# A change to a kernel

A Trainium2 kernel in raw Bass. Each change is traced through the code before it is run; then its result is given, and at the end why.

## The inputs

From the reference program:

~~~python
D_MODEL = 1024
BATCH = 1
SEQ = 512
DEPTH = 2
DEC_BATCH = 8
DEC_SEQ = 8
PAST_LEN = 2048
PAGE_SIZE = 128
D_MIX = D_MODEL
RET_HEADS = 4
RET_DK = D_MIX // 2 // RET_HEADS
RET_DV = RET_DK
RET_WIDTH = RET_HEADS * RET_DV
RET_CHUNK = 128
MLA_HEADS = 4
MLA_NOPE = 128
MLA_ROPE = 64
MLA_DV = (D_MIX - RET_WIDTH) // MLA_HEADS
MLA_WIDTH = MLA_HEADS * MLA_DV
Q_RANK = 384
KV_RANK = 256
MLA_SCALE = (MLA_NOPE + MLA_ROPE) ** -0.5
ATTN_BLOCK = 128
ROPE_BASE = 10000.0
EPS = 1e-6
GN_EPS = 1e-5
NEG_INF = -1e30
IN_COLS = 2 * RET_HEADS * RET_DK + 2 * RET_WIDTH + Q_RANK + KV_RANK + MLA_ROPE + MLA_WIDTH
kernel_name = "hymba_retention_mla_decode_step"
_drawn_inputs = setup_inputs
def setup_inputs(seed: int = 0) -> dict:
    key = jax.random.key(seed)
    ks = jax.random.split(key, 24)
    f32 = jnp.float32
    n_pages = PAST_LEN // PAGE_SIZE
    n_used = DEC_BATCH * n_pages
    n_pool = n_used + n_used // 4
    def nrm(k, shape, scale):
        return jax.random.normal(k, shape, f32) * scale
    def gain(k, n):
        return 1.0 + 0.02 * jax.random.normal(k, (DEPTH, n), f32)
    page_table = jax.random.permutation(ks[0], n_pool)[:n_used].reshape(DEC_BATCH, n_pages).astype(jnp.int32)
    return {
        "x_prompt": nrm(ks[1], (BATCH, SEQ, D_MODEL), 1.0),
        "x_sample": nrm(ks[2], (DEC_BATCH, DEC_SEQ, D_MODEL), 1.0),
        "cache_ckv": nrm(ks[3], (DEPTH, n_pool, PAGE_SIZE, KV_RANK), 1.0),
        "cache_kpe": nrm(ks[4], (DEPTH, n_pool, PAGE_SIZE, MLA_ROPE), 1.0),
        "state_ret": nrm(ks[5], (DEPTH, DEC_BATCH, RET_HEADS, RET_DK, RET_DV), 0.5),
        "page_table": page_table,
        "norm_w": gain(ks[6], D_MODEL),
        "w_in": nrm(ks[7], (DEPTH, D_MODEL, IN_COLS), D_MODEL ** -0.5),
        "q_a_norm_w": gain(ks[8], Q_RANK),
        "w_qb": nrm(ks[9], (DEPTH, Q_RANK, MLA_HEADS * (MLA_NOPE + MLA_ROPE)), Q_RANK ** -0.5),
        "qn_w": gain(ks[10], MLA_NOPE),
        "qp_w": gain(ks[11], MLA_ROPE),
        "kv_a_norm_w": gain(ks[12], KV_RANK),
        "kp_w": gain(ks[13], MLA_ROPE),
        "w_kb": nrm(ks[14], (DEPTH, KV_RANK, MLA_HEADS * MLA_NOPE), KV_RANK ** -0.5),
        "kn_w": gain(ks[15], MLA_NOPE),
        "w_vb": nrm(ks[16], (DEPTH, KV_RANK, MLA_HEADS * MLA_DV), KV_RANK ** -0.5),
        "ret_gn_w": gain(ks[17], RET_WIDTH),
        "w_out": nrm(ks[18], (DEPTH, D_MIX, D_MODEL), D_MIX ** -0.5),
    }
def setup_inputs(seed=0):
    import zlib
    import numpy as np
    out = dict(_drawn_inputs(seed))
    spreads = {}
    factors = {'cache_ckv': 2.788,
     'cache_kpe': 5.388,
     'q_a_norm_w': 8.0,
     'qn_w': 8.0,
     'qp_w': 8.0,
     'kv_a_norm_w': 2.865,
     'kp_w': 2.754,
     'kn_w': 8.0,
     'ret_gn_w': 4.887}
    for name, (base, spread) in spreads.items():
        noise = np.random.default_rng([zlib.crc32(name.encode()), seed]).standard_normal(out[name].shape)
        drawn = base * np.exp(spread * noise) if base else spread * noise
        out[name] = __import__('jax').numpy.asarray(drawn.astype(out[name].dtype))
    for name, factor in factors.items():
        out[name] = (out[name] * factor).astype(out[name].dtype)
    return out
~~~

## The kernel

This version passes the check below. Parts that the changes do not touch are left out, as marked.

~~~python
import numpy as np
import concourse.bass as bass
from concourse import mybir
from concourse.alu_op_type import AluOpType as ALU
FP32 = mybir.dt.float32
FP32R = mybir.dt.float32r
INT32 = mybir.dt.int32
ACT = mybir.ActivationFunctionType
AX = mybir.AxisListType
P = 128
DEPTH, D, SEQ = 2, 1024, 512
NB, NT = 8, 8
PAGE, NPAGE, POOL = 128, 16, 160
H, DK = 4, 128
ROPE, QR, KVR = 64, 384, 256
TILES = SEQ // P + 1
S_TILE = TILES - 1
ST = NB * NT
TOK = SEQ + ST
DC = D // P
KC = KVR // P
QC = QR // P
HW = H * DK
# ... lines 24 to 28 left out
COLS = C_GA + HW
NG = 8
GW = COLS // NG
# ... lines 32 to 35 left out
HALF = NPAGE // 2
QUARTERS = 4
QPAGES = NPAGE // QUARTERS
KT = NPAGE + 1
HQ = H * NT
# ... lines 41 to 43 left out
def constants():
# ... lines 45 to 53 left out
    place = np.stack([p, p % NT], 1).astype(np.float64) + 1.0
# ... lines 55 to 63 left out
    step_mask = np.zeros((P, ST))
# ... lines 65 to 67 left out
    own = np.zeros((P, NB))
# ... lines 69 to 73 left out
    at, place_of, cols = 0, {}, []
# ... lines 75 to 81 left out
def build(nc, x_prompt, x_sample, cache_ckv, cache_kpe, state_ret, page_table, norm_w, w_in, q_a_norm_w,
# ... lines 83 to 85 left out
    def place(name, shape, dt=FP32, at=base):
        n = 4 * int(np.prod(shape[1:]))
        tensor = nc.alloc_sbuf_tensor_at(name, shape, dt, offset=at[0])
        at[0] += (n + 31) // 32 * 32
        return tensor
# ... lines 91 to 95 left out
    ident, ones, neg_half = const_view("ident"), const_view("ones"), const_view("neg_half")
# ... lines 97 to 104 left out
    wqb = place("wqb", [P, QC, H * (DK + ROPE)])
    wkb = place("wkb", [P, KC, HW])
    wq_hi = place("wq_hi", [P, KC, HQ + HW + HQ], FP32R)
    wq_lo = place("wq_lo", [P, KC, HQ + HW + HQ], FP32R)
    wvb = place("wvb", [P, KC, HW])
    pages = place("pages", [1, NB * NPAGE], INT32)
    stat = place("stat", [P, 64])
    rstat = place("rstat", [P, 64])
    pool_tmp = place("pool_tmp", [P, 64])
    A0 = base[0]
    at = [A0]
# ... lines 116 to 121 stand in the diff
    at = [A0]
    qt32 = place("qt32", [P, KC, NB, H, NT], FP32, at)
    qt_hi = place("qt_hi", [P, KC, NB, H, NT], FP32R, at)
    qt_lo = place("qt_lo", [P, KC, NB, H, NT], FP32R, at)
    qp_s = place("qp_s", [P, NB, 2, H, NT], FP32, at)
    s_new = place("s_new", [P, NB, H, NT], FP32, at)
    olat = place("olat", [P, KC, H, ST], FP32, at)
    c_new = place("c_new", [P, KVR], FP32, at)
    D0 = at[0]
    V = place("V", [P, TILES - 1, HW], FP32, at)
    knT = place("knT", [P, H, SEQ], FP32, at)
    qnT = place("qnT", [P, H, TOK], FP32, at)
    qpT = place("qpT", [ROPE, H, TOK], FP32, at)
    kpeT = place("kpeT", [ROPE, TOK], FP32, at)
    E0 = at[0]
    cT = place("cT", [P, KC, TOK], FP32, at)
    kpe = place("kpe", [P, TILES, ROPE], FP32, at)
    kpe_t = place("kpe_t", [P, 2, TILES, ROPE], FP32, at)
    gate = place("gate", [P, 2, 2 * HW], FP32, at)
    squares = place("squares", [P, TILES, KVR], FP32, at)
    qlT = place("qlT", [P, 2, QC, P], FP32, at)
    sq = place("sq", [P, 2, H, DK + ROPE], FP32, at)
    qn = place("qn", [P, H, DK], FP32, at)
    qp = place("qp", [P, 3, H, ROPE], FP32, at)
    kn = place("kn", [P, H, DK], FP32, at)
# ... lines 147 to 196 stand in the diff
        s = nc.alloc_semaphore(name)
        if per_layer:
            layer_sems.append(s)
# ... lines 200 to 205 left out
    norm_in, wsmall_in, xold_in, s0_in, wout0_in = (sem(n) for n in
        ("norm_w_in", "wsmall_in", "xold_in", "s0_in", "wout0_in"))
# ... lines 208 to 210 left out
    out_done, x_out = sem("out_done"), sem("x_out", False)
# ... lines 212 to 214 left out
    w_hi_ok, w_lo_ok, z_in_psum, z_kept = (sem(n) for n in
# ... lines 216 to 226 left out
    rope2, rope_mix, roped, r_turned, r_kept, a_ps, a_ok, o_ps, kvs_ps, s_ok, r_mean, r_rs, r_norm, y_ret = (
# ... lines 228 to 231 left out
    qs_ps, qs_kept, vm_ok, up_ps, up_ok, up_scaled = (sem(n) for n in
        ("step_read_in_psum", "step_read_kept", "step_v_masked", "step_update_in_psum",
         "step_state_added", "step_state_scaled"))
    sc_ps, sc_max, p_ok, pT_ps, pT_kept, po_ps, po_ok = (sem(n) for n in
# ... lines 236 to 249 left out
    OUTS = 9
# ... lines 251 to 266 left out
    def _(sp):
# ... lines 268 to 271 left out
        def spread(dst, src, l, n, done):
            row = src[l:l + 1, :] if isinstance(l, int) else src[bass.ds(l, 1), :]
            sp.dma_start(dst, row.to_broadcast((P, n))).then_inc(done, 16)
        def load_norm(l):
            spread(norm_b[:, :], norm_w, l, D, norm_in)
        def load_w_in(l):
            for k in range(4):
                sp.dma_start(raw[:, k, :, :], w_in_t[l][:, 2 * k:2 * k + 2, 0:GW]).then_inc(raw_in[k], 16)
# ... lines 280 to 307 left out
        with sp.Fori(0, DEPTH) as L:
            def layer(ap):
                return ap[L]
            with sp.Fori(1, NG) as g:
                for k in range(4):
                    sp.wait_ge(w_lo_ok, g * 4 + (k - 3))
                    sp.dma_start(raw[:, k, :, :],
                                 layer(w_in_t)[:, 2 * k:2 * k + 2, bass.ds(g * GW, GW)]).then_inc(raw_in[k], 16)
            sp.wait_ge(lat_ok, TILES)
            sp.wait_ge(kpe_ok, 1)
            sp.dma_start(ckv_p[bass.ds(L, 1), 0, :, :].rearrange("l (t p) k -> p (l t) k", p=P),
                           z[:, 0:S_TILE, C_C:C_C + KVR]).then_inc(out_done, 16)
            sp.dma_start(kpe_p[bass.ds(L, 1), 0, :, :].rearrange("l (t p) k -> p (l t) k", p=P),
                           kpe[:, 0:S_TILE, :]).then_inc(out_done, 16)
            sp.dma_start(ckv_s[bass.ds(L, 1), :, :, :].rearrange("l b t k -> (l b t) k"),
                           zc(S_TILE, C_C, KVR)).then_inc(out_done, 16)
            sp.dma_start(kpe_s[bass.ds(L, 1), :, :, :].rearrange("l b t k -> (l b t) k"),
                           kpe[0:ST, S_TILE, :]).then_inc(out_done, 16)
            sp.wait_ge(stage, 4 * 2)
            for h in range(H):
                sp.dma_start(S0[:, h, :, :], state_ret[bass.ds(L, 1), :, h, :, :]
                             .rearrange("l b k e -> k (l b) e")).then_inc(s0_in, 16)
            sp.wait_ge(s_ok, S_TILE)
            sp.dma_start(ret_p[bass.ds(L, 1), 0, :, :, :].rearrange("l h k e -> k (l h) e"),
                           S[:, (S_TILE - 1) % 2, :, :]).then_inc(out_done, 16)
            sp.wait_ge(up_scaled, H)
            for h in range(H):
                sp.dma_start(ret_s[bass.ds(L, 1), :, h, :, :].rearrange("l b k e -> k (l b) e"),
                               S0[:, h, :, :]).then_inc(out_done, 16)
            def load_page(seq, b, n):
                v = sp.value_load(pages[0:1, seq * NPAGE + n:seq * NPAGE + n + 1] if isinstance(seq, int)
                                  else pages[0:1, bass.ds(seq * NPAGE + n, 1)], min_val=0, max_val=POOL - 1)
                return sp.snap(v + L * POOL)
            ckv_rows = cache_ckv.rearrange("l n p k -> (l n) p k")
            kpe_rows = cache_kpe.rearrange("l n p k -> (l n) p k")
            def load_seq(seq, b, wait):
                for k in range(QUARTERS):
                    numbers = [load_page(seq, b, k * QPAGES + n) for n in range(QPAGES)]
# ... lines 346 to 357 stand in the diff
            sp.dma_start(z[:, 0:S_TILE, 0:D], yp_t).then_inc(xold_in, 16)
            sp.dma_start(z[0:ST, S_TILE, 0:D], ys_t).then_inc(xold_in, 16)
            for k in range(4):
                sp.dma_start(wout0[:, k, :, :], layer(w_out_t)[:, 2 * k:2 * k + 2, 0:N0]).then_inc(wout0_in, 16)
            with sp.Fori(1, NB // 2) as i:
                load_seq(i * 2, 0, i * 2 - 2)
                load_seq(i * 2 + 1, 1, i * 2 - 1)
            sp.wait_ge(stage, 4 * 4)
            for g in range(1, 3):
                for k in range(4):
                    if g == 2:
                        sp.wait_ge(w_lo_ok, 4 * (NG + g - 1) + k + 1)
# ... lines 370 to 375 left out
            for k in range(4):
                sp.wait_ge(w_lo_ok, 4 * (NG + 2) + k + 1)
            load_w_in(nxt)
            for g in range(3):
                cols = slice(OG[g], OG[g + 1])
                sp.wait_ge(x_new, (g + 1) * TILES)
                sp.dma_start(yp_t[:, :, cols], z[:, 0:S_TILE, cols]).then_inc(x_out, 16)
                sp.dma_start(ys_t[:, cols], z[0:ST, S_TILE, cols]).then_inc(x_out, 16)
            sp.wait_ge(out_done, 16 * OUTS)
            sp.wait_ge(norm_in, 16 * 2)
            sp.wait_ge(wsmall_in, 16 * 2 * SMALL)
            for k in range(4):
                sp.wait_ge(raw_in[k], 16 * (NG + 3))
# ... lines 389 to 402 left out
    def _(pe):
# ... lines 404 to 425 left out
        with pe.Fori(0, DEPTH) as L:
# ... lines 427 to 437 left out
            def group(g, par, first):
                pe.wait_ge(w_lo_ok, g * 4 + 4)
                for t in range(TILES):
                    tile_product(g, par, t, first)
            def first_product(t):
                if t == 0:
                    pe.wait_ge(w_lo_ok, 4)
# ... lines 445 to 540 left out
            def ret_turn(t):
# ... lines 542 to 545 left out
                for k in range(2 * H):
                    m = pe.transpose(ps[:, k // H, (k % H) * P:(k % H) * P + n], qk[0:n, t % 2, k, :],
                                     ident[0:n, 0:n])
                m.then_inc(r_turned, 1)
            def ret_scores(t):
                n = rows(t)
# ... lines 552 to 572 stand in the diff
                    pe.wait_ge(s_ok, t)
                for h in range(H):
                    o = ps[0:n, 3, h * DK:(h + 1) * DK]
                    m = pe.matmul(o, am[0:n, h, 0:n], zc(t, C_V + h * DK, DK), start=True, stop=t == 0)
                    if t == S_TILE:
                        m = pe.matmul(o, oT[:, h, :], ident, start=False, stop=True)
                    elif t >= 1:
                        m = pe.matmul(o, qkT[:, h, 0:n], S[:, (t - 1) % 2, h, :], start=False, stop=True)
# ... lines 581 to 610 stand in the diff
                pe.wait_ge(p_ok, n + 1)
                if n >= 1:
                    pe.wait_ge(pT_kept, n)
                for j in range(i + 1):
                    m = pe.transpose(ps[:, 6, j * P:(j + 1) * P], pr[:, j * P:(j + 1) * P], ident)
                m.then_inc(pT_ps, 1)
            def attend(n):
                i, h = divmod(n, H)
                pe.wait_ge(pT_kept, n + 1)
                if n >= 1:
                    pe.wait_ge(po_ok, n)
# ... lines 622 to 634 left out
            for t in range(S_TILE):
                ret_scores(t)
                attn_step(4 * t)
                ret_out(t)
                attn_step(4 * t + 1)
                attn_step(4 * t + 2)
# ... lines 641 to 648 stand in the diff
                if q % (QPAGES // 2) == 0:
                    pe.wait_ge(page_in[QUARTERS * b + q // (QPAGES // 2)], use * (2 * QPAGES * 16))
                if not first:
                    pe.wait_ge(c_lo_ok, n)
# ... lines 653 to 663 stand in the diff
                if q == 0:
                    pe.wait_ge(qs_ok, seq + 1)
                pe.wait_ge(c_lo_ok, n + 1)
# ... lines 667 to 677 left out
            def pair_rotary(n, seq, b, q, first):
# ... lines 679 to 682 left out
                pe.matmul(ps[:, 6, 0:2 * HQ], kpT[:, par, :],
                          qp_s[:, bass.ds(seq, 1), :, :, :].rearrange("p b j h q -> p (b j h q)"),
                          start=True, stop=True).then_inc(rp_ps, 1)
            O_MT, O_MB, O_PV, O_DEN, O_T = 0, P, P + HQ, P + HQ + KVR, P + HQ + KVR + 1
            def tail_max_turn(s):
                pe.wait_ge(m1_ok, s + 1)
                pe.transpose(ps[0:HQ, 7, O_MT:O_MT + P], m1[:, :], ident).then_inc(m1_turned, 1)
            def tail_max_spread(s):
                pe.wait_ge(m2_ok, s + 1)
                pe.matmul(ps[:, 7, O_MB:O_MB + HQ], ones[0:HQ, :], mdiag[:, :], start=True, stop=True)\
                    .then_inc(mb_ps, 1)
            def tail_attend(s, b):
# ... lines 695 to 701 stand in the diff
                        m.then_inc(pv_ps, 1)
                m.then_inc(pv_all, 1)
            def tail_den(s):
# ... lines 705 to 707 left out
            def tail_turn(s):
                pe.wait_ge(on_ok, s + 1)
                for c in range(KC):
                    o = P + HQ + KVR + 16 + c * HQ
                    m = pe.matmul(ps[:, 7, o:o + HQ], on_s[:, c * P:(c + 1) * P], ident[0:HQ, 0:HQ],
# ... lines 713 to 752 left out
            def out_product(g, t):
                n, n_cols = rows(t), OG[g + 1] - OG[g]
                if t == 0:
                    pe.wait_ge(w_lo_ok, 4 * NG + 4 * (g + 1))
# ... lines 757 to 773 left out
    def _(act):
        def keep_hi(t, turned, kept, scale):
            n = rows(t)
            for half in range(2):
                u = 2 * t + half
                act.wait_ge(turned, u + 1)
                act.activation(hT_hi[:, 4 * half:4 * half + 4, t * P:t * P + n],
                               ps[:, 5 + u % 3, :].rearrange("p (c n) -> p c n", c=4)[:, :, 0:n],
                               ACT.Copy, scale=scale).then_inc(kept, 1)
        act.wait_ge(const_in, 32)
        act.wait_ge(cleared, 1)
        with act.Fori(0, DEPTH) as L:
# ... lines 786 to 790 left out
            def split(g, par, first):
                for k in range(4):
# ... lines 793 to 795 left out
                    act.activation(w_hi[:, par, 2 * k:2 * k + 2, :], raw[:, k, :, :], ACT.Copy).then_inc(w_hi_ok, 1)
# ... lines 797 to 810 left out
            act.activation(wq_hi[:, :, HQ:HQ + HW], wkb[:, :, :], ACT.Copy).then_inc(wkb_hi_ok, 1)
# ... lines 812 to 819 left out
            act.activation(wkbT[:, :, :].rearrange("p h (c k) -> p (h c k)", c=KC),
                           ps[:, 6:8, :].rearrange("p b n -> p (b n)"), ACT.Copy).then_inc(wkbT_kept, 1)
# ... lines 822 to 830 left out
            def post_a(t):
# ... lines 832 to 835 left out
                act.activation(qlT[:, t % 2, :, 0:n],
                               ps[:, 0, 0:QC * P].rearrange("p (c n) -> p c n", c=QC)[:, :, 0:n],
                               ACT.Copy).then_inc(lat_kept, 1)
                act.activation(kpeT[:, t * P:t * P + n], ps[0:ROPE, 0, QC * P:QC * P + n], ACT.Copy)\
                    .then_inc(lat_kept, 1)
                act.activation(cT[:, :, t * P:t * P + n],
                               ps[:, 1, 0:KC * P].rearrange("p (c n) -> p c n", c=KC)[:, :, 0:n],
                               ACT.Copy).then_inc(lat_kept, 1)
# ... lines 844 to 851 left out
                if t < S_TILE:
                    act.activation(V[:, t, :], ps[:, 7, :], ACT.Copy).then_inc(v_kept, 1)
            def post_b(t):
                n = rows(t)
                act.wait_ge(q_turned, t + 1)
                act.activation(qnT[:, :, t * P:t * P + n],
                               ps[:, 4, :].rearrange("p (h n) -> p h n", h=H)[:, :, 0:n],
                               ACT.Copy, scale=qkn_w[:, 0:1]).then_inc(q_kept, 1)
# ... lines 860 to 868 left out
                else:
# ... lines 870 to 872 left out
                    act.activation(knT[:, :, t * P:(t + 1) * P],
                                   ps[:, 4, :].rearrange("p (h n) -> p h n", h=H), ACT.Copy).then_inc(k_kept, 1)
# ... lines 875 to 880 left out
            for c in range(KC):
                act.activation(qt32[:, c, :, :, :].rearrange("p b h q -> p h b q"),
                               ps[:, 0, c * H * ST:(c + 1) * H * ST].rearrange("p (h b q) -> p h b q", h=H, b=NB),
                               ACT.Copy).then_inc(absorb_kept, 1)
# ... lines 885 to 889 left out
            def ret_keep(t):
# ... lines 891 to 894 left out
                act.activation(qkT[:, :, 0:n], ps[:, 0:2, :].rearrange("p b (h n) -> p (b h) n", h=H)[:, :, 0:n],
                               ACT.Copy).then_inc(r_kept, 1)
            def attn_step(n):
                i = n // H
# ... lines 899 to 905 stand in the diff
                    act.wait_ge(po_ps, n)
                act.activation(prT[:, 0:(i + 1) * P], ps[:, 6, 0:(i + 1) * P], ACT.Copy).then_inc(pT_kept, 1)
            ret_keep(0)
            for t in range(S_TILE):
                attn_step(4 * t)
                attn_step(4 * t + 1)
                attn_step(4 * t + 2)
# ... lines 913 to 919 stand in the diff
                    .then_inc(up_scaled, 1)
            stage_end(act, 2)
            def keep_pair(n, q, first):
# ... lines 923 to 926 left out
                act.activation(cT_hi[:, par, :, :].rearrange("p a n -> p (a n)"), ps[:, 0, :], ACT.Copy)\
                    .then_inc(c_hi_ok, 1)
                act.wait_ge(kp_turned, n + 1)
                act.activation(kpT[:, par, :], ps[:, 5, 0:P], ACT.Copy).then_inc(kpT_ok, 1)
            def square_pair(n, seq, b, q, first):
# ... lines 932 to 934 left out
                for j in range(2):
# ... lines 936 to 939 left out
                    act.activation(nope[:, b, 2 * q + j, :], src, ACT.Copy).then_inc(kk_kept, 1)
                act.wait_ge(rp_ps, n + 1)
                act.activation(rot[:, b, 2 * q:2 * q + 2, :].rearrange("p n c -> p (n c)"), ps[:, 6, 0:2 * HQ],
                               ACT.Copy).then_inc(rp_kept, 1)
            def tail_exp(s, b):
                act.wait_ge(sh_ok, s + 1)
                act.activation(Pr[:, b, :, :], Ssc[:, b, :, :], ACT.Exp, scale=SCALE).then_inc(pr_ok, 1)
# ... lines 947 to 963 left out
            stage_end(act, 3)
            def split_out(g):
                n = OG[g + 1] - OG[g]
# ... lines 967 to 972 stand in the diff
                        act.wait_ge(raw_in[k], 16 * (NG + g))
                    act.activation(w_hi[:, g % 2, 2 * k:2 * k + 2, 0:n],
                                   raw[:, k, :, 0:n] if g else wout0[:, k, :, :], ACT.Copy).then_inc(w_hi_ok, 1)
# ... lines 976 to 982 left out
    def _(dve):
        def keep_lo(t, turned, hi, kept, scale):
            n = rows(t)
            for half in range(2):
# ... lines 987 to 990 left out
                dve.scalar_tensor_tensor(
                    out=hT_lo[dst], in0=ps[:, 5 + u % 3, :].rearrange("p (c n) -> p c n", c=4)[:, :, 0:n],
                    scalar=scale, in1=hT_hi[dst].bitcast(FP32), op0=ALU.mult, op1=ALU.subtract).then_inc(kept, 1)
# ... lines 994 to 998 left out
        with dve.Fori(0, DEPTH) as L:
            dve.wait_ge(norm_in, 16)
            def norm(t):
                n = rows(t)
                dve.wait_ge(x_rs, t + 1)
                dve.scalar_tensor_tensor(out=zc(t, H0, D), in0=zc(t, 0, D), scalar=rstat[0:n, t:t + 1],
                                         in1=norm_b[0:n, :], op0=ALU.mult, op1=ALU.mult).then_inc(x_normed, 1)
            def split(g, par):
                for k in range(4):
                    dve.wait_ge(w_hi_ok, 4 * g + k + 1)
                    dve.tensor_tensor(w_lo[:, par, 2 * k:2 * k + 2, :], raw[:, k, :, :],
                                      w_hi[:, par, 2 * k:2 * k + 2, :].bitcast(FP32), ALU.subtract)\
                        .then_inc(w_lo_ok, 1)
            def keep_z(g):
                for t in range(TILES):
# ... lines 1014 to 1016 left out
                    dve.tensor_scalar(dst, ps[0:n, t, 0:GW], 1.0, None, ALU.mult).then_inc(z_kept, 1)
# ... lines 1018 to 1034 left out
            dve.tensor_tensor(qkn_w[:, :], qk_w[:, 0:1], qk_w[:, 1:2], ALU.mult).then_inc(qkn_ok, 1)
# ... lines 1036 to 1046 left out
            half = ROPE // 2
# ... lines 1048 to 1066 left out
            def post_q(t):
# ... lines 1068 to 1075 left out
                dve.tensor_reduce(stat[0:n, 32:36], sq[0:n, 1, 0:4, 0:DK], AX.X, ALU.add).then_inc(k_ss, 1)
# ... lines 1077 to 1106 left out
                dve.tensor_tensor(kn[:, :, :], ps[:, 6, :].rearrange("p (h k) -> p h k", h=H),
                                  rstat[:, 32:36].rearrange("p (h o) -> p h o", o=1).to_broadcast((P, H, DK)),
                                  ALU.mult).then_inc(k_ok, 1)
            def gates(t):
# ... lines 1111 to 1116 left out
                dve.tensor_tensor(zc(t, C_GR, HW), zc(t, C_GR, HW), gn_b[0:n, :], ALU.mult).then_inc(gate_ok, 1)
# ... lines 1118 to 1137 left out
            def rope_qk(t):
                n = rows(t)
                if t >= 2:
                    dve.wait_ge(kvs_ps, t - 1)
# ... lines 1142 to 1151 left out
            def ret_mask(t):
# ... lines 1153 to 1157 left out
                dve.tensor_tensor(am[0:n, :, 0:n],
                                  ps[0:n, 2, :].rearrange("p (h n) -> p h n", h=H)[:, :, 0:n],
                                  mask.rearrange("p (o n) -> p o n", o=1).to_broadcast((n, H, n)),
                                  ALU.mult).then_inc(a_ok, 1)
            def ret_state(t):
# ... lines 1163 to 1167 left out
                for h in range(H):
                    dve.bn_aggr(mv[0:n, h, :], bn[0:n, h, :])
                dve.drain()
                dve.sem_inc(r_mean, 1)
# ... lines 1172 to 1178 stand in the diff
                    else:
                        dve.tensor_tensor(new, kv, S[:, (t - 1) % 2, :, :], ALU.add)
                        dve.drain()
                        dve.tensor_tensor(new, new, dec, ALU.mult).then_inc(s_ok, 1)
            def ret_norm(t):
# ... lines 1184 to 1187 left out
                for h in range(H):
                    m = dve.tensor_scalar(on[0:n, h * DK:(h + 1) * DK], ps[0:n, 3, h * DK:(h + 1) * DK],
                                      mv[0:n, h, 0:1], rstat[0:n, 40 + h:41 + h], ALU.subtract, ALU.mult)
                m.then_inc(r_norm, 1)
# ... lines 1192 to 1201 stand in the diff
                i, h = divmod(n, H)
                dve.wait_ge(po_ps, n + 1)
                dve.reciprocal(mx[:, n, 3:4], mx[:, n, 2:3])
                dve.drain()
                y = z[:, i, C_GA + h * DK:C_GA + (h + 1) * DK]
                dve.scalar_tensor_tensor(out=y, in0=ps[:, 7, 0:DK], scalar=mx[:, n, 3:4], in1=y,
                                         op0=ALU.mult, op1=ALU.mult).then_inc(po_ok, 1)
            NBLK = H * S_TILE
            def attn_step(n):
                if n + 1 < NBLK:
# ... lines 1212 to 1216 left out
            for t in range(S_TILE):
                ret_mask(t)
                attn_step(4 * t)
                ret_state(t)
                attn_step(4 * t + 1)
                rope_qk(t + 1)
# ... lines 1223 to 1236 stand in the diff
            def keep_pair(n, q, first):
                par = q % 2
                dve.wait_ge(c_hi_ok, n + 1)
# ... lines 1240 to 1242 left out
            def beside_w(seq, b):
                c0 = b * (HQ + HW)
                for dst, src in ((wq_hi, qt_hi), (wq_lo, qt_lo)):
                    m = dve.tensor_copy(dst[:, :, c0:c0 + HQ],
                                        src[:, :, bass.ds(seq, 1), :, :].rearrange("p c b h q -> p c (b h q)")
                                        .bitcast(FP32))
                m.then_inc(qs_ok, 1)
            def sum_pair(n, b, q):
# ... lines 1251 to 1253 left out
                dve.tensor_reduce(kss[:, hs, 2 * k:2 * k + 2, :],
                                  ksq[:, q % 2, :, c0:c0 + HW].rearrange("p j (h k) -> p j h k", h=H),
                                  AX.X, ALU.add).then_inc(kk_ss, 1)
            def half_scores(s, b, hs):
                dve.wait_ge(rp_kept, s * PAIRS + (hs + 1) * (PAIRS // 2))
                dve.wait_ge(kk_rs, s * PAIRS + (hs + 1) * (PAIRS // 2))
                half = slice(hs * HALF, (hs + 1) * HALF)
# ... lines 1261 to 1265 left out
                dve.tensor_tensor(Ssc[:, b, half, :], rot[:, b, half, :], Tn[:, :, :], ALU.add).then_inc(ds_ok, 1)
# ... lines 1267 to 1273 left out
            def tail_diag(s):
# ... lines 1275 to 1277 left out
                dve.tensor_scalar(mdiag[:, :], ident[0:HQ, 0:HQ], m2[:, 0:1], None, ALU.mult).then_inc(m2_ok, 1)
            def tail_shift(s, b):
                dve.wait_ge(mb_ps, s + 1)
                dve.tensor_tensor(Ssc[:, b, :, :], Ssc[:, b, :, :],
                                  ps[:, 7, P:P + HQ].rearrange("p (o c) -> p o c", o=1)
                                  .to_broadcast((P, KT, HQ)), ALU.subtract).then_inc(sh_ok, 1)
# ... lines 1284 to 1343 left out
            def split_out(g):
                n = OG[g + 1] - OG[g]
                for k in range(4):
                    dve.wait_ge(w_hi_ok, 4 * (NG + g) + k + 1)
                    dve.tensor_tensor(w_lo[:, g % 2, 2 * k:2 * k + 2, 0:n],
                                      raw[:, k, :, 0:n] if g else wout0[:, k, :, :],
                                      w_hi[:, g % 2, 2 * k:2 * k + 2, 0:n].bitcast(FP32), ALU.subtract)\
                        .then_inc(w_lo_ok, 1)
# ... lines 1352 to 1356 left out
            for g in range(3):
# ... lines 1358 to 1360 left out
                for t in range(TILES):
# ... lines 1362 to 1364 left out
                    dve.tensor_tensor(x, ps[0:n, t, 0:n_cols], x, ALU.add).then_inc(x_new, 1)
            layer_end(dve, "vector")
    @block.gpsimd
    def _(pool):
# ... lines 1369 to 1380 left out
        with pool.Fori(0, DEPTH) as L:
# ... lines 1382 to 1401 left out
            pool.wait_ge(out_done, 16 * 4)
            stage_end(pool, 1)
            def rope_sin(t):
# ... lines 1405 to 1409 left out
                pool.tensor_tensor(t2[0:n, :, :, :].rearrange("p h a k -> p (h a) k"), src,
                                   tab.to_broadcast((n, 4 * H, DK // 2)), ALU.mult).then_inc(rope2, 1)
            def decay_qk(t):
# ... lines 1413 to 1416 left out
                pool.tensor_tensor(qk[0:n, t % 2, :, :], qk[0:n, t % 2, :, :], dec.to_broadcast((n, 2 * H, DK)),
                                   ALU.mult).then_inc(roped, 1)
            def ret_root(t):
                n = rows(t)
                pool.wait_ge(r_mean, t + 1)
                if t >= 1:
                    pool.wait_ge(r_norm, t)
                inv_root(rstat[0:n, 40:44], mv[0:n, :, 1], pool_tmp[0:n, 40:44], 4, 1.0, GN_EPS, r_rs, n)
            def ret_y(t):
                n = rows(t)
                pool.wait_ge(r_norm, t + 1)
                pool.tensor_tensor(zc(t, C_GR, HW), zc(t, C_GR, HW), on[0:n, :], ALU.mult).then_inc(y_ret, 1)
            rope_sin(0)
            decay_qk(0)
# ... lines 1431 to 1448 stand in the diff
            def spread_col(ap):
                return ap.rearrange("p (a b) -> p a b", a=1).to_broadcast((P, 2, H))
            def pair_norms(n, s, q, first):
# ... lines 1452 to 1455 left out
                pool.tensor_tensor(tmp, kss[:, hs, c, :], spread_col(key_mean[:, 0:1]), ALU.mult)
                pool.drain()
                pool.tensor_tensor(tmp, tmp, spread_col(key_mean[:, 1:2]), ALU.add)
# ... lines 1459 to 1491 left out
~~~

## The check

Each version is built for the chip and then run in the instruction-level simulator with its race detector on. The run must end, and the outputs must be finite and agree with the reference within bounds. A version can fail by a data race, a semaphore race, a deadlock, NaN or inf, wrong values, a read of memory that it has not written, or a refusal by the build. The simulator fills memory that was never written with NaN and refuses most reads of bytes that still belong to an earlier tile. The race detector takes semaphore waits and drains, with what follows from them, as order. Queue order serves between TensorE's matmuls and transposes, except in the row-tile case below; on another engine it does not order a compute instruction's write after an earlier compute instruction's read, whatever the distance. It also counts as data races, when nothing orders them, two engines on one PSUM bank and 32-partition quadrant, reads included; two matmuls from different row tiles of one tiling mode into one bank and quadrant; and two Pool instructions in which different Q7 cores both read or both write the same 16 partitions, the cores being counted from each operand's start partition. A wait on an engine's compute instruction covers its earlier compute instructions. Most reads of SBUF or PSUM bytes last written under another tensor's name are refused, padding included.

## Change 1, to the kernel above

~~~diff
--- before.py
+++ after.py
@@ -116,6 +116,7 @@
     hT_hi = place("hT_hi", [P, DC, TOK], FP32R, at)
     hT_lo = place("hT_lo", [P, DC, TOK], FP32R, at)
     raw = place("raw", [P, 4, 2, GW], FP32, at)
+    W_HI1 = at[0] + 4 * DC * GW
     w_hi = place("w_hi", [P, 2, DC, GW], FP32R, at)
     w_lo = place("w_lo", [P, 2, DC, GW], FP32R, at)
     assert at[0] <= nc.sbuf_usable_end, at[0]
@@ -147,50 +148,59 @@
     wkbT = place("wkbT", [P, H, KVR], FP32, at)
     assert at[0] <= nc.sbuf_usable_end, at[0]
     at = [E0]
+    T1 = at[0]
     t1 = place("t1", [P, 2 * H, 2, DK // 2], FP32, at)
     t2 = place("t2", [P, 2 * H, 2, DK // 2], FP32, at)
-    qk = place("qk", [P, 2, 2 * H, DK], FP32, at)
     qkT = place("qkT", [P, 2 * H, P], FP32, at)
     am = place("am", [P, H, P], FP32, at)
     S = place("S", [P, 2, H, DK], FP32, at)
-    S0 = place("S0", [P, H, NB, DK], FP32, at)
     V0 = at[0]
-    vm = place("vm", [P, NB, DK], FP32, at)
+    vm = [nc.alloc_sbuf_tensor_at("vm0", [P, NB, DK], FP32, offset=T1), place("vm1", [P, NB, DK], FP32, at)]
     oT = place("oT", [P, H, ST], FP32, at)
     on = place("on", [P, HW], FP32, at)
     bn = place("bn", [P, H, 6], FP32, at)
     mv = place("mv", [P, H, 2], FP32, at)
     assert at[0] <= nc.sbuf_usable_end, at[0]
     mx = place("mx", [P, 16, 4], FP32, at)
-    assert at[0] <= nc.sbuf_usable_end, at[0]
+    END = nc.sbuf_usable_end // 64 * 64
+    S0_AT = END - 4 * H * NB * DK
+    QK_AT = S0_AT - 2 * 4 * 2 * HW
+    assert at[0] <= QK_AT, (at[0], QK_AT)
+    S0 = nc.alloc_sbuf_tensor_at("S0", [P, H, NB, DK], FP32, offset=S0_AT)
+    qk = nc.alloc_sbuf_tensor_at("qk", [P, 2, 2 * H, DK], FP32, offset=QK_AT)
     at = [V0]
     pr = place("pr", [P, SEQ], FP32, at)
     prT = place("prT", [P, SEQ], FP32, at)
     at = [D0]
-    ckv = place("ckv", [P, 2, NPAGE, KVR], FP32, at)
-    kp = place("kp", [P, 2, NPAGE, ROPE], FP32, at)
+    KP_AT = S0_AT - 4 * NPAGE * ROPE
+    assert KP_AT >= QK_AT + 4 * 2 * HW and NPAGE * KVR <= H * NB * DK
+    ckv = [nc.alloc_sbuf_tensor_at("ckv0", [P, NPAGE, KVR], FP32, offset=S0_AT),
+           place("ckv1", [P, NPAGE, KVR], FP32, at)]
+    kp = [nc.alloc_sbuf_tensor_at("kp0", [P, NPAGE, ROPE], FP32, offset=KP_AT),
+          place("kp1", [P, NPAGE, ROPE], FP32, at)]
     cT_hi = place("cT_hi", [P, 2, 2 * KC, P], FP32R, at)
     cT_lo = place("cT_lo", [P, 2, 2 * KC, P], FP32R, at)
-    kpT = place("kpT", [P, 2, P], FP32, at)
     ksq = place("ksq", [P, 2, 2, HQ + HW], FP32, at)
     kss = place("kss", [P, 2, HALF, H], FP32, at)
     kss_t = place("kss_t", [P, 2, 2, H], FP32, at)
     krs = place("krs", [P, 2, HALF, H], FP32, at)
     nope = place("nope", [P, 2, NPAGE, HQ], FP32, at)
     rot = place("rot", [P, 2, NPAGE, HQ], FP32, at)
-    Ssc = place("Ssc", [P, 2, KT, HQ], FP32, at)
     Pr = place("Pr", [P, 2, KT, HQ], FP32, at)
-    Tn = place("Tn", [P, HALF, HQ], FP32, at)
     m1 = place("m1", [P, HQ], FP32, at)
     m2 = place("m2", [HQ, 1], FP32, at)
     mdiag = place("mdiag", [HQ, HQ], FP32, at)
     den = place("den", [P, HQ], FP32, at)
     rden = place("rden", [HQ, 1], FP32, at)
     on_s = place("on_s", [HQ, KVR], FP32, at)
-    assert at[0] <= nc.sbuf_usable_end, at[0]
     N0 = OG[1] - OG[0]
-    assert at[0] <= nc.sbuf_usable_end - 4 * DC * N0, at[0]
-    wout0 = place("wout0", [P, 4, 2, N0], FP32, [(nc.sbuf_usable_end - 4 * DC * N0) // 64 * 64])
+    at[0] = max(at[0], W_HI1)
+    wout0 = place("wout0", [P, 4, 2, N0], FP32, at)
+    assert at[0] <= W_HI1 + 4 * DC * GW, (at[0], W_HI1)
+    kpT = place("kpT", [P, 2, P], FP32, at)
+    Ssc = place("Ssc", [P, 2, KT, HQ], FP32, at)
+    Tn = place("Tn", [P, HALF, HQ], FP32, at)
+    assert at[0] <= KP_AT, (at[0], KP_AT)
     ps = nc.alloc_psum_tensor("ps", [P, 8, 512], FP32)
     layer_sems = []
     def sem(name, per_layer=True):
@@ -346,12 +356,14 @@
                     if wait is not None:
                         sp.wait_ge(pv_ps, wait * QUARTERS + (k + 1))
                     for n, v in enumerate(numbers):
-                        sp.dma_start(kp[:, b, k * QPAGES + n, :], kpe_rows[bass.ds(v, 1), :, :]
+                        sp.dma_start(kp[b][:, k * QPAGES + n, :], kpe_rows[bass.ds(v, 1), :, :]
                                      .rearrange("l p k -> (l p) k")).then_inc(page_in[QUARTERS * b + k], 16)
-                        sp.dma_start(ckv[:, b, k * QPAGES + n, :], ckv_rows[bass.ds(v, 1), :, :]
+                        sp.dma_start(ckv[b][:, k * QPAGES + n, :], ckv_rows[bass.ds(v, 1), :, :]
                                      .rearrange("l p k -> (l p) k")).then_inc(page_in[QUARTERS * b + k], 16)
+            sp.wait_ge(out_done, 16 * OUTS)
+            sp.wait_ge(kvs_ps, S_TILE)
+            load_seq(0, 0, None)
             sp.wait_ge(stage, 4 * 3)
-            load_seq(0, 0, None)
             load_seq(1, 1, None)
             sp.wait_ge(x_out, 16 * X_OUTS)
             sp.sem_clear(x_out)
@@ -552,21 +564,34 @@
                 pe.wait_ge(r_kept, t + 1)
                 if t >= 1:
                     pe.wait_ge(a_ok, t)
+                    pe.wait_ge(s_ok, t)
                 for h in range(H):
                     m = pe.matmul(ps[0:n, 2, h * P:h * P + n], qkT[:, H + h, 0:n], qkT[:, h, 0:n],
                                   start=True, stop=True)
                 m.then_inc(a_ps, 1)
+            def step_read():
+                pe.wait_ge(s0_in, 16 * H)
+                for h in range(H):
+                    for b in range(NB):
+                        m = pe.matmul(ps[:, 0, h * ST + b * NT:h * ST + (b + 1) * NT], S0[:, h, b, :],
+                                      qkT[:, h, b * NT:(b + 1) * NT], start=True, stop=True)
+                m.then_inc(qs_ps, 1)
+            def step_update(h):
+                pe.wait_ge(vm_ok, h + 1)
+                if h == 1:
+                    pe.wait_ge(po_ok, NBLK)
+                if h >= 2:
+                    pe.wait_ge(up_ok, h - 1)
+                for half in range(2):
+                    m = pe.matmul(ps[:, 4 + 2 * (h % 2) + half, :], qk[0:ST, S_TILE % 2, H + h, :],
+                                  vm[h % 2][0:ST, 4 * half:4 * half + 4, :].rearrange("p b e -> p (b e)"),
+                                  start=True, stop=True)
+                m.then_inc(up_ps, 1)
             def ret_out(t):
                 n = rows(t)
+                pe.wait_ge(a_ok, t + 1)
                 if t == S_TILE:
-                    pe.wait_ge(s0_in, 16 * H)
-                    for h in range(H):
-                        for b in range(NB):
-                            m = pe.matmul(ps[:, 5, h * ST + b * NT:h * ST + (b + 1) * NT], S0[:, h, b, :],
-                                          qkT[:, h, b * NT:(b + 1) * NT], start=True, stop=True)
-                    m.then_inc(qs_ps, 1)
                     pe.wait_ge(qs_kept, 1)
-                pe.wait_ge(a_ok, t + 1)
                 if t >= 1:
                     pe.wait_ge(r_norm, t)
                 if 1 <= t < S_TILE:
@@ -581,30 +606,18 @@
                 m.then_inc(o_ps, 1)
                 if t < S_TILE:
                     for h in range(H):
-                        m = pe.matmul(ps[:, 4, h * DK:(h + 1) * DK], qk[0:n, t % 2, H + h, :],
+                        m = pe.matmul(ps[:, 2, h * DK:(h + 1) * DK], qk[0:n, t % 2, H + h, :],
                                       zc(t, C_V + h * DK, DK), start=True, stop=True)
                     m.then_inc(kvs_ps, 1)
-                else:
-                    for h in range(H):
-                        pe.wait_ge(vm_ok, h + 1)
-                        if h == 0:
-                            pe.wait_ge(po_ok, NBLK)
-                        if h >= 1:
-                            pe.wait_ge(up_ok, h)
-                        for half in range(2):
-                            m = pe.matmul(ps[:, 6 + half, :], qk[0:n, t % 2, H + h, :],
-                                          vm[0:n, 4 * half:4 * half + 4, :].rearrange("p b e -> p (b e)"),
-                                          start=True, stop=True)
-                        m.then_inc(up_ps, 1)
             NBLK = H * S_TILE
             def scores(n):
                 i, h = divmod(n, H)
-                if n >= 1:
-                    pe.wait_ge(p_ok, n)
+                if n >= 2:
+                    pe.wait_ge(p_ok, n - 1)
                 keys = (i + 1) * P
-                pe.matmul(ps[:, 5, 0:keys], qnT[:, h, i * P:(i + 1) * P], knT[:, h, 0:keys],
+                pe.matmul(ps[:, 4 + n % 2, 0:keys], qnT[:, h, i * P:(i + 1) * P], knT[:, h, 0:keys],
                           start=True, stop=False)
-                pe.matmul(ps[:, 5, 0:keys], qpT[:, h, i * P:(i + 1) * P], kpeT[:, 0:keys],
+                pe.matmul(ps[:, 4 + n % 2, 0:keys], qpT[:, h, i * P:(i + 1) * P], kpeT[:, 0:keys],
                           start=False, stop=True).then_inc(sc_ps, 1)
             def turn_probs(n):
                 i = n // H
@@ -641,8 +654,12 @@
                 ret_turn(t + 1)
                 attn_step(4 * t + 3)
             ret_scores(S_TILE)
+            step_read()
             attn_step(NBLK)
+            step_update(0)
             ret_out(S_TILE)
+            for h in range(1, H):
+                step_update(h)
             stage_end(pe, 2)
             CUT = (HQ + HW) // 2
             def turn_pair(n, b, q, use, first):
@@ -653,11 +670,11 @@
                 for j in range(2):
                     for c in range(KC):
                         m = pe.transpose(ps[:, 0, (2 * j + c) * P:(2 * j + c + 1) * P],
-                                         ckv[:, b, 2 * q + j, c * P:(c + 1) * P], ident)
+                                         ckv[b][:, 2 * q + j, c * P:(c + 1) * P], ident)
                 m.then_inc(c_turned, 1)
                 if not first:
                     pe.wait_ge(kpT_ok, n)
-                pe.transpose(ps[:, 5, 0:P], kp[:, b, 2 * q:2 * q + 2, :].rearrange("p n k -> p (n k)"), ident)\
+                pe.transpose(ps[:, 5, 0:P], kp[b][:, 2 * q:2 * q + 2, :].rearrange("p n k -> p (n k)"), ident)\
                     .then_inc(kp_turned, 1)
             def pair_keys(n, seq, b, q, first):
                 par = q % 2
@@ -695,7 +712,7 @@
                 pe.wait_ge(pr_ok, s + 1)
                 for n in range(KT):
                     r = ST if n == NPAGE else P
-                    rhs = c_new[0:r, :] if n == NPAGE else ckv[:, b, n, :]
+                    rhs = c_new[0:r, :] if n == NPAGE else ckv[b][:, n, :]
                     m = pe.matmul(ps[0:HQ, 7, O_PV:O_PV + KVR], Pr[0:r, b, n, :], rhs,
                                   start=n == 0, stop=n == KT - 1)
                     if n % QPAGES == QPAGES - 1:
@@ -899,7 +916,7 @@
                 act.wait_ge(sc_max, n + 1)
                 if n >= 1:
                     act.wait_ge(pT_ps, n)
-                act.activation(pr[:, 0:(i + 1) * P], ps[:, 5, 0:(i + 1) * P], ACT.Exp,
+                act.activation(pr[:, 0:(i + 1) * P], ps[:, 4 + n % 2, 0:(i + 1) * P], ACT.Exp,
                                bias=mx[:, n, 1:2], scale=SCALE, accum_out=mx[:, n, 2:3]).then_inc(p_ok, 1)
                 act.wait_ge(pT_ps, n + 1)
                 if n >= 1:
@@ -913,7 +930,7 @@
                 ret_keep(t + 1)
                 attn_step(4 * t + 3)
             act.wait_ge(qs_ps, 1)
-            act.activation(oT[:, :, :].rearrange("p h n -> p (h n)"), ps[:, 5, 0:H * ST], ACT.Copy).then_inc(qs_kept, 1)
+            act.activation(oT[:, :, :].rearrange("p h n -> p (h n)"), ps[:, 0, 0:H * ST], ACT.Copy).then_inc(qs_kept, 1)
             for h in range(H):
                 act.wait_ge(up_ok, h + 1)
                 act.activation(S0[:, h, :, :], S0[:, h, :, :], ACT.Copy, scale=float(np.exp(NT * np.float64(LOG_G[h]))))\
@@ -967,6 +984,8 @@
                 if g == 0:
                     act.wait_ge(wout0_in, 16 * 4)
                 for k in range(4):
+                    if k == 0 and g == 1:
+                        act.wait_ge(w_lo_ok, 4 * (NG + 1))
                     if k == 0 and g == 2:
                         act.wait_ge(out_ps, TILES)
                     if g:
@@ -1172,7 +1191,7 @@
                 if t < S_TILE:
                     dve.wait_ge(kvs_ps, t + 1)
                     new = S[:, t % 2, :, :]
-                    kv = ps[:, 4, :].rearrange("p (h k) -> p h k", h=H)
+                    kv = ps[:, 2, :].rearrange("p (h k) -> p h k", h=H)
                     dec = const_view("chunk_decay").rearrange("p (h o) -> p h o", o=1).to_broadcast((P, H, DK))
                     if t == 0:
                         dve.tensor_tensor(new, kv, dec, ALU.mult).then_inc(s_ok, 1)
@@ -1192,10 +1211,10 @@
             def attn_max(n):
                 i = n // H
                 dve.wait_ge(sc_ps, n + 1)
-                diag = ps[:, 5, i * P:(i + 1) * P]
+                diag = ps[:, 4 + n % 2, i * P:(i + 1) * P]
                 dve.tensor_tensor(diag, diag, const_view("future"), ALU.add)
                 dve.drain()
-                dve.tensor_reduce(mx[:, n, 0:1], ps[:, 5, 0:(i + 1) * P], AX.X, ALU.max)
+                dve.tensor_reduce(mx[:, n, 0:1], ps[:, 4 + n % 2, 0:(i + 1) * P], AX.X, ALU.max)
                 dve.drain()
                 dve.tensor_scalar(mx[:, n, 1:2], mx[:, n, 0:1], -SCALE, None, ALU.mult).then_inc(sc_max, 1)
             def attn_out(n):
@@ -1223,14 +1242,21 @@
                 attn_step(4 * t + 2)
                 ret_norm(t)
                 attn_step(4 * t + 3)
+            def step_add(h):
+                dve.wait_ge(up_ps, h + 1)
+                b0 = 4 + 2 * (h % 2)
+                dve.tensor_tensor(S0[:, h, :, :].rearrange("p b e -> p (b e)"),
+                                  ps[:, b0:b0 + 2, :].rearrange("p b n -> p (b n)"),
+                                  S0[:, h, :, :].rearrange("p b e -> p (b e)"), ALU.add).then_inc(up_ok, 1)
             ret_mask(S_TILE)
             attn_step(NBLK)
+            dve.wait_ge(qs_ps, 1)
+            step_add(0)
             ret_state(S_TILE)
+            step_add(1)
             ret_norm(S_TILE)
-            for h in range(H):
-                dve.wait_ge(up_ps, h + 1)
-                dve.tensor_tensor(S0[:, h, :, :].rearrange("p b e -> p (b e)"), ps[:, 6:8, :].rearrange("p b n -> p (b n)"),
-                                  S0[:, h, :, :].rearrange("p b e -> p (b e)"), ALU.add).then_inc(up_ok, 1)
+            step_add(2)
+            step_add(3)
             stage_end(dve, 2)
             for b in range(2):
                 dve.memset(Ssc[ST:P, b, NPAGE, :], NEG)
@@ -1431,18 +1457,25 @@
             for t in range(TILES):
                 if t + 1 < TILES:
                     rope_sin(t + 1)
-                ret_root(t)
-                if t + 1 < TILES:
+                if t < S_TILE:
+                    ret_root(t)
                     decay_qk(t + 1)
-                ret_y(t)
-            pool.wait_ge(po_ok, H * S_TILE)
-            for h in range(H):
-                if h >= 1:
-                    pool.wait_ge(up_ps, h)
+                    ret_y(t)
+            def step_mask(h):
+                if h == 1:
+                    pool.wait_ge(po_ok, H * S_TILE)
+                if h >= 2:
+                    pool.wait_ge(up_ps, h - 1)
                 v = zc(S_TILE, C_V + h * DK, DK).rearrange("p (o k) -> p o k", o=1)
                 own = const_view("own")[0:ST, :].rearrange("p (b o) -> p b o", o=1)
-                pool.tensor_tensor(vm[0:ST, :, :], v.to_broadcast((ST, NB, DK)), own.to_broadcast((ST, NB, DK)),
-                                   ALU.mult).then_inc(vm_ok, 1)
+                pool.tensor_tensor(vm[h % 2][0:ST, :, :], v.to_broadcast((ST, NB, DK)),
+                                   own.to_broadcast((ST, NB, DK)), ALU.mult).then_inc(vm_ok, 1)
+            step_mask(0)
+            step_mask(1)
+            ret_root(S_TILE)
+            step_mask(2)
+            ret_y(S_TILE)
+            step_mask(3)
             pool.wait_ge(out_done, 16 * 9)
             stage_end(pool, 2)
             key_mean = const_view("key_mean")
~~~

### Trace

1. Hunks in order.
 - `W_HI1` marks where slot 1 of `w_hi` begins.
 - Stage-2 layout: `qk` and `S0` move to the top of SBUF. `vm` becomes two buffers, `vm0` at `T1` and `vm1` at `V0`.
 - Stage-3 layout: `ckv[0]` goes on `S0`, `kp[0]` just below it, and `wout0` into slot 1 of `w_hi`. `kpT`, `Ssc` and `Tn` follow.
 - SP: `load_seq(0, 0, None)` moves ahead of stage 12, behind `out_done` and `kvs_ps`.
 - PE: `step_read` uses bank 0, `step_update` uses banks 4-7, the state product uses bank 2, and scores alternate banks 4 and 5.
 - ACT and DVE follow those banks. ACT gains a `w_lo_ok` wait. DVE gains `step_add`, interleaved.
 - Pool: `step_mask` is interleaved with `ret_root` and `ret_y`.

2. Stage-2 space, in bytes from A0. hT takes 36864, `raw` 13056 and each `w_hi` slot 13056 (GW = 3264/8 = 408). So W_HI1 = A0+62976, slot 1 ends at 76032 and `w_lo` ends at 102144. D0 = 12288 and E0 = 49408. Stage 2 adds 18432 up to V0 and then 7552, ending at 75392. QK_AT is END-24576. The passing code's `w_lo` already proves usable_end ≥ A0+102144, so this assert holds.

3. Stage-3 space. From D0: 16384 + 4096 + 8192 + 8704 + 576 + 8192 + 4352 + 1472 = 51968, so A0+64256, which is past W_HI1. `wout0` ends at 64256 + 32·N0. The slot assert needs 32·N0 ≤ 11776, so N0 ≤ 368. `OG` is left out; three groups over 1024 columns average about 341, so the assert holds for a nearly even split but is not proved. The tail adds 6400 and must stay below END-20480, so END ≥ A0+91136+32·N0. The old sum was 12288+78848+32·N0, the same number, and that passed. The only difference is rounding END down to 64, which matters only if usable_end is not a multiple of 64.

4. Does `vm0` overwrite live `t1`? Both are 4096 B at T1. Pool reaches `step_mask(0)` after `decay_qk(4)`, which rewrites the `qk` that the rope mix produced from `t1` and `t2`. Its wait (lines 1413-1416) is left out, but it must follow the mix that writes `qk`. PE reads `vm0` in rows 0:ST, all written under that name.

5. `vm1` covers `pr` and `prT` exactly (2048+2048). `step_mask(1)` waits `po_ok` ≥ 16. The last `attend` precedes that and itself waits `pT_kept` 16, so both buffers are finished with. Masks 2 and 3 wait `up_ps` 1 and 2, the reads of slots 0 and 1. Reuse is ordered.

6. Scores. `scores(2)` waits `p_ok` 1, so exp 0, the last reader of bank 4, is done. `scores(9)` waits 8, so exps 0..7 are done, and 7 used bank 5. `scores(15)` waits 14, covering n=13. DVE's max precedes each exp through `sc_max`. Bank 4 no longer carries the state product, so nothing else meets it inside the loop.

7. Bank 2. `ret_out(t)` now waits `a_ok` t+1 at its top, before the product overwrites the scores that `ret_mask` read. `ret_scores(t)` waits `s_ok` t. For t=0's state the signalling instruction is itself the reader; for t≥1 the read precedes `dve.drain()` and the signalling multiply. DVE runs `ret_state(t)` before `ret_mask(t+1)`, and PE issues `ret_out(t)` before `ret_scores(t+1)`, so no cycle forms.

8. Bank 0. `ret_scores(4)` waits `r_kept` 5, so ACT has emptied banks 0-1 before `step_read`. ACT copies after `qs_ps`, and `ret_out(4)` waits `qs_kept`. ACT reaches that copy only after its attention work; of ACT's work, PE's `attn_step(NBLK)` (body left out) needs only what is earlier.

9. Banks 4-7. Update 0 writes 4 and 5; the preceding `attend(15)` follows exp 15 through `pT_kept`. Update 1 writes 6 and 7: bank 6 is released by `pT_kept` 16, bank 7 by the explicit `po_ok` NBLK. Update 2 waits `up_ok` 1 and update 3 waits 2, matching the `step_add` that read each pair. The PSUM skill page raises an error on a shared bank and quadrant even for reads, but no unordered pair remains here.

10. Could the interleaving lock?
 - PE: scores, read, attend 15, U0 (`vm_ok` 1), `ret_out`, U1 (`vm_ok` 2, `po_ok` 16), U2 (3, `up_ok` 1), U3 (4, `up_ok` 2).
 - DVE: `po_ok` 16, A0, state (gives `r_mean` 5), A1, norm (needs `r_rs` 5), A2, A3.
 - Pool: M0, M1, root, M2 (`up_ps` 1), `ret_y` (`r_norm` 5), M3 (`up_ps` 2).
 - A0 needs U0, which needs M0, which comes after `ret_y(3)`. State needs `ret_out`. A1 needs U1, which needs M1. Root needs state. Norm needs root and comes after A1. U3 needs M3, which needs norm and U1. Every edge points backward, so it drains.

11. `S0`. PE reads it in `step_read`; DVE's first write stands behind `dve.wait_ge(qs_ps, 1)`. ACT scales after each `up_ok`, and the stores follow `up_scaled` H. The loads into `S0` come after stage 8, past `wkbT` and the `w_lo` bytes.

12. Early `load_seq(0, 0, None)`. `ckv[0]` overwrites `S0` while its stores may be reading. The skill's DMA page says only the full increment means landed. `out_done` gets 4+1+4 = 9 increments of 16, and `16 * OUTS` is 144, all of them. `kp[0]` spans QK_AT+4096..+8192, slot 1 of `qk`. Slot 1 serves t=1 and 3; the last reader is the t=3 state product, closed by `kvs_ps` 4. U0-U3 read slot 0 (4 % 2). The other stage-2 buffers end below QK_AT. `page_in` is counted as before.

13. `wout0` is loaded after stage 12, when stage-2 buffers there are dead. `split_out(1)` on ACT overwrites it in `w_hi` slot 1. Its wait `w_lo_ok` 4·9 = 36 means DVE has read all four quarters, and each of those waited on ACT's `w_hi_ok` for the same quarter, so ACT's own reads are covered too. DVE's split 0 needs only ACT's split 0, so there is no loop. `split_out(0)` writes slot 0 and `w_lo`, over stage-3 buffers that `stage_end(3)` retires.

14. `Ssc` is memset after `stage_end(dve, 2)`, as before, at an address clear of `kp[0]` by the `KP_AT` assert. Operands: `step_add` has one PSUM input; no Pool operand is in PSUM.

15. Weighing. No certain fault was found. The remaining doubts are the unseen `OG` (N0 ≤ 368), END rounding, and the unseen wait in `decay_qk`. The riskiest new access is the early page load onto `S0` and slot 1 of `qk`; `sp.wait_ge(out_done, 16 * OUTS)` with `sp.wait_ge(kvs_ps, S_TILE)` closes it. The forecast is that the version passes.

Verdict before the run: it passes the check (chance of passing: 82 in 100).

### Result

The version passed the check.

## Why change 1 passed

A near version failed with a data race:

~~~text
RaceCondition: Single-core race (core 0)
WRITE(w_lo_72) without proper synchronization with prior op READ(wout0_134) which is Activation instruction #622, but this WRITE is only synchronized with Activation instructions through #621.
Prior Instruction I-6225 : ACT Activation out=[dt.float32r@w_hi_71_set+816:[[6528, 128], [408, 2], [1, 344]]] in=[dt.float32@wout0_134_set+688:[[2752, 128], [1, 688]], 0, 1, 0] func=ActivationFunctionType.Copy  update:S[w_hi_ready]++1
[cut]
~~~

From that version to this one:

~~~diff
--- before.py
+++ after.py
@@ -117,4 +117,5 @@
     hT_lo = place("hT_lo", [P, DC, TOK], FP32R, at)
     raw = place("raw", [P, 4, 2, GW], FP32, at)
+    W_HI1 = at[0] + 4 * DC * GW
     w_hi = place("w_hi", [P, 2, DC, GW], FP32R, at)
     w_lo = place("w_lo", [P, 2, DC, GW], FP32R, at)
@@ -180,5 +181,4 @@
     cT_hi = place("cT_hi", [P, 2, 2 * KC, P], FP32R, at)
     cT_lo = place("cT_lo", [P, 2, 2 * KC, P], FP32R, at)
-    kpT = place("kpT", [P, 2, P], FP32, at)
     ksq = place("ksq", [P, 2, 2, HQ + HW], FP32, at)
     kss = place("kss", [P, 2, HALF, H], FP32, at)
@@ -187,7 +187,5 @@
     nope = place("nope", [P, 2, NPAGE, HQ], FP32, at)
     rot = place("rot", [P, 2, NPAGE, HQ], FP32, at)
-    Ssc = place("Ssc", [P, 2, KT, HQ], FP32, at)
     Pr = place("Pr", [P, 2, KT, HQ], FP32, at)
-    Tn = place("Tn", [P, HALF, HQ], FP32, at)
     m1 = place("m1", [P, HQ], FP32, at)
     m2 = place("m2", [HQ, 1], FP32, at)
@@ -196,7 +194,11 @@
     rden = place("rden", [HQ, 1], FP32, at)
     on_s = place("on_s", [HQ, KVR], FP32, at)
-    assert at[0] <= nc.sbuf_usable_end, at[0]
     N0 = OG[1] - OG[0]
+    at[0] = max(at[0], W_HI1)
     wout0 = place("wout0", [P, 4, 2, N0], FP32, at)
+    assert at[0] <= W_HI1 + 4 * DC * GW, (at[0], W_HI1)
+    kpT = place("kpT", [P, 2, P], FP32, at)
+    Ssc = place("Ssc", [P, 2, KT, HQ], FP32, at)
+    Tn = place("Tn", [P, HALF, HQ], FP32, at)
     assert at[0] <= KP_AT, (at[0], KP_AT)
     ps = nc.alloc_psum_tensor("ps", [P, 8, 512], FP32)
@@ -983,4 +985,6 @@
                     act.wait_ge(wout0_in, 16 * 4)
                 for k in range(4):
+                    if k == 0 and g == 1:
+                        act.wait_ge(w_lo_ok, 4 * (NG + 1))
                     if k == 0 and g == 2:
                         act.wait_ge(out_ps, TILES)
~~~

The easiest place to break is the reuse of `wout0`'s bytes in the output product's splits. Those splits run after the earlier stage buffers are dead, but `wout0` itself is still an input to `split_out(0)`.

In the near version `wout0` followed `kpT`, `Ssc` and `Tn`. Recounted from the printed shapes with N0 = 344 (the message's `[1, 344]`), it ran from A0+70656 to A0+81664, while `w_lo` starts at A0+76032. DVE's split for k = 0 waits only for ACT's k = 0. Its write of `w_lo` likely hit the last 128 bytes of `wout0`'s quarter 1, A0+73408 to 76160. The message names that reader: offset +688 is quarter 1, instruction #622, with order only through #621. The rule, that a write needs order after an earlier read on another engine, comes from the check and the message.

Moving the three tensors behind `wout0` puts it at A0+64256 to 75264, inside slot 1 of `w_hi`, and `assert at[0] <= W_HI1 + 4 * DC * GW` keeps it below `w_lo`. `split_out(0)` writes `w_hi` slot 0 and `w_lo` slot 0, so neither touches it. ACT's `split_out(1)` does write slot 1, and `act.wait_ge(w_lo_ok, 4 * (NG + 1))` holds it until DVE has finished all four quarters. Dropping that wait alone was not run.

On a chip. No chip run of this version is shown, and a pass in the simulator leaves that open.

The trace in hindsight. The forecast was right. Steps 2, 3 and 13 decided it: they place `wout0` in slot 1 and count `w_lo_ok` to 36. Step 13 closed the slot-1 overwrite, but did not say that the slot's end also keeps `wout0` clear of `w_lo` during split 0, the risk the near version met; step 15 ranked the early page load as riskier instead.

Steps 3 and 15 left `OG` open: the message gives N0 = 344, within 368. The pass settles END's rounding: the sum 91136 + 11008 = 102144 fitted under it. Step 4 leaned on a left-out wait for `decay_qk`, and steps 8 and 9 on the left-out `attn_step` body; the simulator run met no race there.

To carry over. When a staged input is laid over the ping-pong buffers its own split writes, compare byte ranges quarter by quarter: a write released by quarter k must not touch a quarter that another engine has yet to read. Then check the wait that guards the first later write into the staged bytes.
